# Rescheduled attention score pipeline, per-head loading of the PEER query weights, and a new ScalarE order in the PEER stage

A Trainium2 kernel in raw Bass, reviewed for correctness before it was run.

## The reference

~~~python
import math
import jax, jax.numpy as jnp
from jax import lax
import numpy as np
D_MODEL = 1024
BATCH = 1
SEQ = 1024
DEPTH = 1
DA_QK_DIM = 64
DA_V_DIM = 2 * DA_QK_DIM
DA_WIDTH = D_MODEL // 2
DA_HEADS = DA_WIDTH // DA_V_DIM
DA_QK_COLS = 2 * DA_HEADS * DA_QK_DIM
ROPE_DIM = DA_QK_DIM // 4
ROPE_THETA = 500000.0
Q_BLOCK = 128
ML_WIDTH = D_MODEL // 2
ML_HEADS = 4
ML_HEAD_DIM = ML_WIDTH // ML_HEADS
ML_CONV = 5
ML_CHUNK = 64
STAB_INIT = -1e30
N_BRANCH = 2
IN_SPLIT_SIZES = (DA_QK_COLS, DA_QK_COLS, DA_WIDTH,
                  ML_WIDTH, ML_WIDTH, ML_WIDTH, ML_WIDTH, 4 * ML_HEADS,
                  N_BRANCH * D_MODEL)
IN_COLS = sum(IN_SPLIT_SIZES)
N_KEYS = 128
N_EXPERTS = N_KEYS * N_KEYS
PEER_HEADS = 8
PEER_QDIM = 256
PEER_TOPK = 16
PEER_TOK_BLOCK = 128
DN_ALPHA = (2 * DEPTH) ** 0.25
DN_BETA = (8 * DEPTH) ** -0.25
LN_EPS = 1e-5
kernel_name = "hybrid_diffattn_mlstm_peer_encoder"
def layer_norm(x, g, b):
    xf = x.astype(jnp.float32)
    mu = xf.mean(-1, keepdims=True)
    var = jnp.square(xf - mu).mean(-1, keepdims=True)
    return ((xf - mu) * lax.rsqrt(var + LN_EPS) * g.astype(jnp.float32)
            + b.astype(jnp.float32)).astype(x.dtype)
def rms_norm(x, g):
    xf = x.astype(jnp.float32)
    y = xf * lax.rsqrt(jnp.mean(xf * xf, -1, keepdims=True) + LN_EPS)
    return (y * g.astype(jnp.float32)).astype(x.dtype)
def head_layer_norm(x, g):
    xf = x.astype(jnp.float32)
    mu = xf.mean(-1, keepdims=True)
    var = jnp.square(xf - mu).mean(-1, keepdims=True)
    y = (xf - mu) * lax.rsqrt(var + LN_EPS)
    return y.reshape(x.shape[:-2] + (-1,)) * g.astype(jnp.float32)
def partial_rope(t, cos, sin):
    half = ROPE_DIM // 2
    c = cos[None, :, None, None, :]
    s = sin[None, :, None, None, :]
    t1 = t[..., :half].astype(jnp.float32)
    t2 = t[..., half:ROPE_DIM].astype(jnp.float32)
    rot = jnp.concatenate([t1 * c - t2 * s, t2 * c + t1 * s], -1).astype(t.dtype)
    return jnp.concatenate([rot, t[..., ROPE_DIM:]], -1)
def diff_attention(q, k, v, lam_params, subln_g, lambda_init):
    B, S, H, _, Dq = q.shape
    lp = lam_params.astype(jnp.float32)
    lam = jnp.exp(jnp.sum(lp[0] * lp[1])) - jnp.exp(jnp.sum(lp[2] * lp[3])) + lambda_init
    nb = S // Q_BLOCK
    qb = (q * (Dq ** -0.5)).reshape(B, nb, Q_BLOCK, H, 2, Dq).transpose(1, 0, 3, 4, 2, 5)
    kh = k.transpose(0, 2, 3, 1, 4)
    vh = v.transpose(0, 2, 1, 3)
    def block(qblk):
        s = jnp.einsum('bhmqd,bhmkd->bhmqk', qblk, kh,
                       preferred_element_type=jnp.float32)
        p = jax.nn.softmax(s, axis=-1)
        a = p[:, :, 0] - lam * p[:, :, 1]
        return jnp.einsum('bhqk,bhkd->bhqd', a.astype(vh.dtype), vh)
    o = lax.map(block, qb)
    o = o.transpose(1, 0, 3, 2, 4).reshape(B, S, H, -1)
    o = rms_norm(o, subln_g) * (1.0 - lambda_init)
    return o.reshape(B, S, -1)
def mlstm_chunkwise(q, k, v, i_pre, log_f):
    B, H, S, D = q.shape
    nc = S // ML_CHUNK
    to_chunks = lambda t: jnp.moveaxis(t.reshape(B, H, nc, ML_CHUNK, *t.shape[3:]), 2, 0)
    qc, kc, vc = to_chunks(q), to_chunks(k), to_chunks(v)
    ic = to_chunks(i_pre)
    bc = jnp.cumsum(to_chunks(log_f), axis=-1)
    causal_in_chunk = jnp.tril(jnp.ones((ML_CHUNK, ML_CHUNK), bool))
    def step(carry, inp):
        C, n, m = carry
        qj, kj, vj, ij, bj = inp
        bL = bj[..., -1]
        dmat = jnp.where(causal_in_chunk, bj[..., :, None] - bj[..., None, :] + ij[..., None, :], -jnp.inf)
        inter = bj + m[..., None]
        m_row = jnp.maximum(inter, dmat.max(-1))
        w_inter = jnp.exp(inter - m_row)
        s = jnp.einsum('bhjd,bhld->bhjl', qj, kj) * jnp.exp(dmat - m_row[..., None])
        num = w_inter[..., None] * jnp.einsum('bhjd,bhde->bhje', qj, C) + jnp.einsum('bhjl,bhle->bhje', s, vj)
        den = w_inter * jnp.einsum('bhjd,bhd->bhj', qj, n) + s.sum(-1)
        h = num / jnp.maximum(jnp.abs(den), jnp.exp(-m_row))[..., None]
        g = bL[..., None] - bj + ij
        m_new = jnp.maximum(bL + m, g.max(-1))
        a = jnp.exp(bL + m - m_new)
        wk = jnp.exp(g - m_new[..., None])
        C = a[..., None, None] * C + jnp.einsum('bhl,bhld,bhle->bhde', wk, kj, vj)
        n = a[..., None] * n + jnp.einsum('bhl,bhld->bhd', wk, kj)
        return (C, n, m_new), h
    init = (jnp.zeros((B, H, D, D), jnp.float32), jnp.zeros((B, H, D), jnp.float32),
            jnp.full((B, H), STAB_INIT, jnp.float32))
    _, hs = lax.scan(step, init, (qc, kc, vc, ic, bc))
    return jnp.moveaxis(hs, 0, 2).reshape(B, H, S, D)
def depthwise_conv_centred(x, w, b):
    pad = (w.shape[0] - 1) // 2
    y = lax.conv_general_dilated(x, w[:, None, :].astype(x.dtype), window_strides=(1,),
                                 padding=[(pad, pad)], dimension_numbers=('NWC', 'WIO', 'NWC'),
                                 feature_group_count=x.shape[-1])
    return y + b
def mlstm_branch(ml_q, ml_k, ml_v, ml_o, ml_g, conv_w, conv_b, gate_b, norm_g):
    B, S, _ = ml_q.shape
    qk = jax.nn.silu(depthwise_conv_centred(jnp.concatenate([ml_q, ml_k], -1), conv_w, conv_b))
    q, k = jnp.split(qk.astype(jnp.float32), 2, axis=-1)
    heads = lambda t: t.reshape(B, S, ML_HEADS, ML_HEAD_DIM).transpose(0, 2, 1, 3)
    q, k, v = heads(q), heads(k) * (ML_HEAD_DIM ** -0.5), heads(ml_v.astype(jnp.float32))
    gates = (ml_g.astype(jnp.float32).reshape(B, S, 4, ML_HEADS)
             + gate_b.astype(jnp.float32)).transpose(2, 0, 3, 1)
    i_fw, f_fw, i_bw, f_bw = gates[0], gates[1], gates[2], gates[3]
    h_fw = mlstm_chunkwise(q, k, v, i_fw, jax.nn.log_sigmoid(f_fw))
    flip = lambda t: jnp.flip(t, axis=2)
    h_bw = flip(mlstm_chunkwise(flip(q), flip(k), flip(v), flip(i_bw), flip(jax.nn.log_sigmoid(f_bw))))
    h = (h_fw + h_bw).transpose(0, 2, 1, 3)
    h = head_layer_norm(h, norm_g) * jax.nn.sigmoid(ml_o.astype(jnp.float32))
    return h.astype(ml_q.dtype)
def peer(x, w_q, sub_keys, u_tab, v_tab):
    B, S, D = x.shape
    T = B * S
    xt = x.reshape(T, D)
    q = (xt @ w_q).reshape(T, PEER_HEADS, 2, PEER_QDIM // 2)
    s = jnp.einsum('thpd,pnd->thpn', q, sub_keys, preferred_element_type=jnp.float32)
    sc, idx = lax.top_k(s, PEER_TOPK)
    cand = (sc[:, :, 0, :, None] + sc[:, :, 1, None, :]).reshape(T, PEER_HEADS, -1)
    cand_idx = (idx[:, :, 0, :, None] * N_KEYS + idx[:, :, 1, None, :]).reshape(T, PEER_HEADS, -1)
    top_sc, top_pos = lax.top_k(cand, PEER_TOPK)
    experts = jnp.take_along_axis(cand_idx, top_pos, axis=-1)
    gates = jax.nn.softmax(top_sc, axis=-1)
    nb = T // PEER_TOK_BLOCK
    def block(args):
        xb, eb, gb = args
        act = jax.nn.gelu(jnp.einsum('ted,td->te', u_tab[eb], xb), approximate=False)
        return jnp.einsum('te,ted->td', gb * act, v_tab[eb])
    y = lax.map(block, (xt.reshape(nb, PEER_TOK_BLOCK, D),
                        experts.reshape(nb, PEER_TOK_BLOCK, -1),
                        gates.reshape(nb, PEER_TOK_BLOCK, -1).astype(x.dtype)))
    return y.reshape(B, S, D)
def setup_inputs(seed: int = 0) -> dict:
    key = jax.random.key(seed)
    ks = jax.random.split(key, 20)
    L, D = DEPTH, D_MODEL
    nrm = lambda k, shape, scale: jax.random.normal(k, shape, jnp.float32) * scale
    fbias = jnp.linspace(3.0, 6.0, ML_HEADS, dtype=jnp.float32)
    zb = jnp.zeros((ML_HEADS,), jnp.float32)
    gate_base = jnp.stack([zb, fbias, zb, fbias])[None]
    return {
        "x": nrm(ks[0], (BATCH, SEQ, D), 1.0),
        "w_in": nrm(ks[1], (L, D, IN_COLS), D ** -0.5),
        "da_lambda": nrm(ks[2], (L, 4, DA_QK_DIM), 0.1),
        "da_subln_g": 1.0 + nrm(ks[3], (L, DA_V_DIM), 0.02),
        "ml_conv_w": nrm(ks[4], (L, ML_CONV, 2 * ML_WIDTH), ML_CONV ** -0.5),
        "ml_conv_b": nrm(ks[5], (L, 2 * ML_WIDTH), 0.02),
        "ml_gate_b": gate_base + nrm(ks[6], (L, 4, ML_HEADS), 0.1),
        "ml_norm_g": 1.0 + nrm(ks[7], (L, ML_WIDTH), 0.02),
        "w_branch_attn": nrm(ks[8], (L, DA_WIDTH, D), DA_WIDTH ** -0.5),
        "w_branch_mlstm": nrm(ks[9], (L, ML_WIDTH, D), ML_WIDTH ** -0.5),
        "w_out": nrm(ks[10], (L, D, D), DN_BETA * D ** -0.5),
        "ln1_g": 1.0 + nrm(ks[11], (L, D), 0.02),
        "ln1_b": nrm(ks[12], (L, D), 0.02),
        "peer_w_q": nrm(ks[13], (L, D, PEER_HEADS * PEER_QDIM), D ** -0.5),
        "peer_sub_keys": nrm(ks[14], (L, 2, N_KEYS, PEER_QDIM // 2), (PEER_QDIM // 2) ** -0.5),
        "peer_u": nrm(ks[15], (L, N_EXPERTS, D), D ** -0.5),
        "peer_v": nrm(ks[16], (L, N_EXPERTS, D), DN_BETA),
        "ln2_g": 1.0 + nrm(ks[17], (L, D), 0.02),
        "ln2_b": nrm(ks[18], (L, D), 0.02),
    }
def reference(x, w_in, da_lambda, da_subln_g, ml_conv_w, ml_conv_b, ml_gate_b, ml_norm_g,
              w_branch_attn, w_branch_mlstm, w_out, ln1_g, ln1_b,
              peer_w_q, peer_sub_keys, peer_u, peer_v, ln2_g, ln2_b):
    B, S, D = x.shape
    split_at = [int(c) for c in np.cumsum(IN_SPLIT_SIZES)[:-1]]
    pos = jnp.arange(S, dtype=jnp.float32)
    inv_freq = ROPE_THETA ** (-jnp.arange(0, ROPE_DIM, 2, dtype=jnp.float32) / ROPE_DIM)
    ang = pos[:, None] * inv_freq[None, :]
    cos, sin = jnp.cos(ang), jnp.sin(ang)
    for l in range(DEPTH):
        lambda_init = 0.8 - 0.6 * math.exp(-0.3 * l)
        proj = x @ w_in[l]
        da_q, da_k, da_v, ml_q, ml_k, ml_v, ml_o, ml_g, br_g = jnp.split(proj, split_at, axis=-1)
        qa = partial_rope(da_q.reshape(B, S, DA_HEADS, 2, DA_QK_DIM), cos, sin)
        ka = partial_rope(da_k.reshape(B, S, DA_HEADS, 2, DA_QK_DIM), cos, sin)
        va = da_v.reshape(B, S, DA_HEADS, DA_V_DIM)
        y_attn = diff_attention(qa, ka, va, da_lambda[l], da_subln_g[l], lambda_init)
        y_mlstm = mlstm_branch(ml_q, ml_k, ml_v, ml_o, ml_g, ml_conv_w[l], ml_conv_b[l],
                               ml_gate_b[l], ml_norm_g[l])
        gates = jax.nn.sigmoid(br_g.reshape(B, S, N_BRANCH, D))
        merged = gates[:, :, 0] * (y_attn @ w_branch_attn[l]) + gates[:, :, 1] * (y_mlstm @ w_branch_mlstm[l])
        x = layer_norm(DN_ALPHA * x + (merged @ w_out[l]).astype(x.dtype), ln1_g[l], ln1_b[l])
        y_peer = peer(x, peer_w_q[l], peer_sub_keys[l], peer_u[l], peer_v[l])
        x = layer_norm(DN_ALPHA * x + y_peer.astype(x.dtype), ln2_g[l], ln2_b[l])
    return x
_drawn_inputs = setup_inputs
def setup_inputs(seed=0):
    import zlib
    import numpy as np
    out = dict(_drawn_inputs(seed))
    spreads = {}
    factors = {'da_subln_g': 3.19, 'ml_conv_b': 4.164, 'ml_norm_g': 4.091, 'ln2_g': 2.875, 'ln2_b': 2.903}
    for name, (base, spread) in spreads.items():
        noise = np.random.default_rng([zlib.crc32(name.encode()), seed]).standard_normal(out[name].shape)
        drawn = base * np.exp(spread * noise) if base else spread * noise
        out[name] = __import__('jax').numpy.asarray(drawn.astype(out[name].dtype))
    for name, factor in factors.items():
        out[name] = (out[name] * factor).astype(out[name].dtype)
    return out
~~~

## The kernel before

This version passed the check below.

Parts that the change does not touch are left out, as marked.

~~~python
import math
import numpy as np
import concourse.bass as bass
from concourse import mybir
from contextlib import ExitStack
F32 = mybir.dt.float32
U32 = mybir.dt.uint32
ALU = mybir.AluOpType
ACT = mybir.ActivationFunctionType
AX = mybir.AxisListType
P = 128
SEQ = 1024
D_MODEL = 1024
TILES = SEQ // P
KT = D_MODEL // P
HALF = 512
N_KEYS = 128
TOPK = 16
PEER_HEADS = 8
LN_EPS = 1e-5
DN_ALPHA = 2 ** 0.25
NEG = -3.0e38
def at_least(engine, sem, value):
    if not (isinstance(value, int) and value <= 0):
        engine.wait_ge(sem, value)
class Chain:
    def __init__(self, engine, sem, passed=None):
        self.engine, self.sem, self.passed, self.start, self.n = engine, sem, passed, 0, 0
    def mark(self, instruction):
        instruction.then_inc(self.sem, 1)
        self.n += 1
    def wait(self):
        self.engine.wait_ge(self.sem, self.start + self.n)
    def step(self, instruction):
        self.mark(instruction)
        self.wait()
    def step_apart(self, instruction):
        self.step(instruction)
        self.engine.sem_inc(self.passed, 1)
U_RING = 8
V_RING = 8
DIAG_RING = 4
ROUTES = 4
DVE_FINISH_STEPS = 6
def peer_stage(nc, ctx, consts, x1t, x1_rows, w_q_dram, keys_t_dram, u_dram, v_dram, ln2_g_dram, ln2_b_dram, out_dram, prefetch=None):
    def sb(name, shape, dt=F32):
        return ctx.enter_context(nc.sbuf_tensor(name, shape, dt))
    def ps(name, shape, dt=F32):
        return ctx.enter_context(nc.psum_tensor(name, shape, dt))
    def sem(name):
        return ctx.enter_context(nc.semaphore(name))
    ident, iota16 = consts["ident"], consts["iota16"]
    w_q = sb("w_q", [P, KT, 2 * PEER_HEADS * P])
    keys_t = sb("keys_t", [P, 2, N_KEYS])
    ln2_g = sb("ln2_g", [P, D_MODEL])
    ln2_b = sb("ln2_b", [P, D_MODEL])
    x_next = sb("x_next", [P, D_MODEL])
    x_tile = sb("x_tile", [P, D_MODEL])
    resid = sb("resid", [P, D_MODEL])
    u_rows = [sb(f"u_rows{r}", [P, D_MODEL]) for r in range(U_RING)]
# ... lines 61 to 75 left out
    neg_max = sb("neg_max", [P, ROUTES])
    gate_e = sb("gate_e", [P, ROUTES, TOPK])
    gate_z = sb("gate_z", [P, ROUTES])
    gate_r = sb("gate_r", [P, ROUTES])
    dots = sb("dots", [P, ROUTES, TOPK])
    gelu = sb("gelu", [P, ROUTES, TOPK])
    weight = sb("weight", [P, ROUTES, TOPK])
    diag = sb("diag", [P, DIAG_RING, P])
    stats = sb("stats", [P, 2, 6])
    mean_var = sb("mean_var", [P, 2])
    rstd = sb("rstd", [P, 2])
    q_ps = ps("q_ps", [P, 2, P])
    score_ps = [ps(f"score_ps{r}", [P, 2, N_KEYS]) for r in range(2)]
    y_ps = [ps(f"y_ps{r}", [P, HALF]) for r in range(2)]
    weights_in = sem("d_weights_in")
    ln_in = sem("d_ln_in")
    x_in = sem("d_x_in")
    x_taken = sem("d_x_taken")
    q_ready = sem("d_q_ready")
    q_copied = sem("d_q_copied")
    scored = sem("d_scored")
    scores_read = sem("d_scores_read")
    routed = sem("d_routed")
    topped = sem("d_topped")
    gated = sem("d_gated")
    u_in = [sem(f"d_u_in{r}") for r in range(U_RING)]
    v_in = [sem(f"d_v_in{r}") for r in range(V_RING)]
    u_read = sem("d_u_read")
    gelu_done = sem("d_gelu_done")
    weighed = sem("d_weighed")
    diag_done = sem("d_diag_done")
# ... lines 107 to 110 left out
    normed = sem("d_normed")
    stored = sem("d_stored")
    dve_chain = sem("d_dve_chain")
    dve_passed, pool_passed = sem("d_dve_passed"), sem("d_pool_passed")
    SLOTS = PEER_HEADS * TOPK
    def all_tiles(tile_program, engine):
        tile_program(0, True, False)
        with engine.Fori(1, TILES - 1) as tile:
            tile_program(tile, False, False)
        tile_program(TILES - 1, False, True)
    with nc.Block() as block:
        @block.sync
        def _(sp):
            sp.dma_start(x_next[:, :], x1_rows[0:P, :]).then_inc(x_in, 16)
            sp.dma_start(keys_t[:, :, :], keys_t_dram.rearrange("h d n -> d h n")).then_inc(weights_in, 16)
            if prefetch is None:
                for k in range(KT):
                    sp.dma_start(w_q[:, k, :], w_q_dram[k * P:(k + 1) * P, :]).then_inc(weights_in, 16)
            sp.dma_start(ln2_g[:, :], ln2_g_dram.partition_broadcast(P)).then_inc(ln_in, 16)
            sp.dma_start(ln2_b[:, :], ln2_b_dram.partition_broadcast(P)).then_inc(ln_in, 16)
            def tile_program(tile, first, last):
                if not last:
                    sp.wait_ge(x_taken, tile + 1)
                    sp.dma_start(x_next[:, :], x1_rows[bass.ds((tile + 1) * P, P), :]).then_inc(x_in, 16)
                if not first:
                    sp.wait_ge(normed, tile)
                    sp.dma_start(out_dram[bass.ds((tile - 1) * P, P), :], resid[:, :]).then_inc(stored, 16)
            all_tiles(tile_program, sp)
            sp.wait_ge(normed, TILES)
            sp.dma_start(out_dram[(TILES - 1) * P:TILES * P, :], resid[:, :]).then_inc(stored, 16)
            sp.wait_ge(stored, 16 * TILES)
        @block.gpsimd
        def _(pool):
            def gather(rows, landed, table, route, slot):
                pool.sem_inc(pool_passed, 1)
                nc.gpsimd.indirect_dma_start(
                    rows[:, :], None, table, bass.IndirectOffsetOnAxis(ap=expert[route][:, slot:slot + 1], axis=0)
                ).then_inc(landed, 16)
            def gather_u(tile, h):
                pool.wait_ge(routed, tile * PEER_HEADS + h + 1)
                for s in range(TOPK):
                    at_least(pool, u_read, tile * SLOTS + h * TOPK + s - U_RING + 1)
                    gather(u_rows[s % U_RING], u_in[s % U_RING], u_dram, h % ROUTES, s)
            def gather_v(tile, h):
                for s in range(TOPK):
                    at_least(pool, v_summed, tile * SLOTS + h * TOPK + s - V_RING + 1)
                    gather(v_rows[s % V_RING], v_in[s % V_RING], v_dram, h % ROUTES, s)
            def tile_program(tile, first, last):
                for h in range(PEER_HEADS):
                    if h + 1 < PEER_HEADS:
                        gather_u(tile, h + 1)
                    elif not last:
                        gather_u(tile + 1, 0)
                    gather_v(tile, h)
            gather_u(0, 0)
            all_tiles(tile_program, pool)
        @block.tensor
        def _(pe):
            def score(tile, h):
                n = tile * PEER_HEADS + h
                at_least(pe, q_copied, n)
                for p in range(2):
                    for k in range(KT):
                        last = nc.tensor.matmul(q_ps[:, p, :], w_q[:, k, (2 * h + p) * P:(2 * h + p + 1) * P],
                                                x1t[:, k, bass.ds(tile * P, P)], start=(k == 0), stop=(k == KT - 1))
                last.then_inc(q_ready, 1)
                pe.wait_ge(q_copied, n + 1)
                at_least(pe, scores_read, n - 1)
                for p in range(2):
                    last = nc.tensor.matmul(score_ps[h % 2][:, p, :], q_t[:, p, :], keys_t[:, p, :],
                                            start=True, stop=True)
                last.then_inc(scored, 1)
            def sum_v(tile, h):
                for s in range(TOPK):
                    n = tile * SLOTS + h * TOPK + s
                    pe.wait_ge(diag_done, n + 1)
                    use = tile * (SLOTS // V_RING) + (h * TOPK + s) // V_RING + 1
                    pe.wait_ge(v_in[s % V_RING], use * 16)
                    for c in range(2):
                        last = nc.tensor.matmul(y_ps[c][:, :], diag[:, s % DIAG_RING, :],
                                                v_rows[s % V_RING][:, c * HALF:(c + 1) * HALF],
                                                start=(h == 0 and s == 0), stop=(h == PEER_HEADS - 1 and s == TOPK - 1))
                    last.then_inc(v_summed, 1)
            def tile_program(tile, first, last):
                for h in range(PEER_HEADS):
                    if h + 2 < PEER_HEADS:
                        score(tile, h + 2)
                    elif not last:
                        score(tile + 1, h + 2 - PEER_HEADS)
                    if h == 0:
                        at_least(pe, y_read, tile)
                    sum_v(tile, h)
            pe.wait_ge(weights_in, 16 * (1 if prefetch is not None else 1 + KT))
            if prefetch is not None:
                pe.wait_ge(*prefetch)
            score(0, 0)
            score(0, 1)
            all_tiles(tile_program, pe)
        @block.scalar
        def _(act):
            def copy_queries(tile, h):
                n = tile * PEER_HEADS + h
                act.wait_ge(q_ready, n + 1)
                at_least(act, scored, n)
                nc.scalar.activation(q_t[:, :, :], q_ps[:, :, :], ACT.Copy).then_inc(q_copied, 1)
            def exponentials(tile, h):
                r = h % ROUTES
                act.wait_ge(topped, tile * PEER_HEADS + h + 1)
                nc.scalar.activation(gate_e[:, r, :], top[:, r, :], ACT.Exp, bias=neg_max[:, r:r + 1],
                                     accum_out=gate_z[:, r:r + 1]).then_inc(gated, 1)
            def tile_program(tile, first, last):
                for h in range(PEER_HEADS):
                    r = h % ROUTES
                    n = tile * SLOTS + h * TOPK
                    if h + 2 < PEER_HEADS:
                        copy_queries(tile, h + 2)
                    elif not last:
                        copy_queries(tile + 1, h + 2 - PEER_HEADS)
                    act.wait_ge(u_read, n + TOPK)
                    nc.scalar.activation(gelu[:, r, :], dots[:, r, :], ACT.Gelu).then_inc(gelu_done, 1)
                    if h + 1 < PEER_HEADS:
                        exponentials(tile, h + 1)
                    elif not last:
                        exponentials(tile + 1, 0)
                    if h == 0 and not first:
                        root(tile - 1)
                    act.wait_ge(weighed, tile * PEER_HEADS + h + 1)
                    for s in range(TOPK):
                        at_least(act, v_summed, n + s - DIAG_RING + 1)
                        nc.scalar.activation(diag[:, s % DIAG_RING, :], ident[:, :], ACT.Copy,
                                             scale=weight[:, r, s:s + 1]).then_inc(diag_done, 1)
            def root(tile):
                act.wait_ge(var_ready, tile + 1)
                nc.scalar.activation(rstd[:, 1:2], rstd[:, 0:1], ACT.Sqrt).then_inc(std_ready, 1)
            copy_queries(0, 0)
            copy_queries(0, 1)
            exponentials(0, 0)
            all_tiles(tile_program, act)
            root(TILES - 1)
        @block.vector
        def _(dve):
            v = nc.vector
            def topk(chain, tile, h):
                n = tile * PEER_HEADS + h
                r = h % ROUTES
                dve.wait_ge(scored, n + 1)
# ... lines 257 to 283 left out
                chain.step_apart(v.max(top[:, r, 8:16], cand_rest[:, :]))
                v.tensor_scalar(neg_max[:, r:r + 1], top[:, r, 0:1], -1.0, None, ALU.mult).then_inc(topped, 1)
                chain.step(v.max_index(top_pos[:, 8:16], top[:, r, 8:16], cand_rest[:, :]))
                v.tensor_scalar(pos_half[:, 0, :], top_pos[:, :], 4, None, ALU.logical_shift_right)
                chain.step(v.tensor_scalar(pos_half[:, 1, :], top_pos[:, :], 15, None, ALU.bitwise_and))
                chain.step(v.tensor_copy(pos_half_f[:, :, :], pos_half[:, :, :]))
                for p in range(2):
# ... lines 291 to 308 left out
            def weigh(chain, tile, h):
                r = h % ROUTES
                n = tile * PEER_HEADS + h
                dve.wait_ge(gated, n + 1)
                chain.step(v.reciprocal(gate_r[:, r:r + 1], gate_z[:, r:r + 1]))
# ... lines 314 to 316 left out
            def finish(chain, tile):
# ... lines 318 to 326 left out
                chain.step(v.bn_aggr(mean_var[:, :], stats[:, :, :].rearrange("p a b -> p (a b)")))
                v.tensor_scalar(rstd[:, 0:1], mean_var[:, 1:2], LN_EPS, None, ALU.add).then_inc(var_ready, 1)
                dve.wait_ge(std_ready, tile + 1)
                chain.step(v.reciprocal(rstd[:, 0:1], rstd[:, 1:2]))
# ... lines 331 to 334 left out
            def x_start(chain, tile, first):
                if not first:
                    at_least(dve, stored, (tile - 1) * 16)
                    chain.step(v.tensor_scalar(resid[:, :], x_tile[:, :], DN_ALPHA, None, ALU.mult))
                dve.wait_ge(x_in, (tile + 1) * 16)
                v.tensor_copy(x_tile[:, :], x_next[:, :]).then_inc(x_taken, 1)
                dve.wait_ge(x_taken, tile + 1)
            def tile_program(tile, first, last):
                chain.n = 0 if not first else chain.n
                if not first:
                    chain.start = first_steps + (tile - 1) * (first_steps - routed_steps + DVE_FINISH_STEPS)
                x_start(chain, tile, first)
                for h in range(PEER_HEADS):
                    dot(tile, h)
                    if h + 1 < PEER_HEADS:
                        topk(chain, tile, h + 1)
                    elif not last:
                        topk(chain, tile + 1, 0)
                    if h == 0 and not first:
                        finish(chain, tile - 1)
                    weigh(chain, tile, h)
# ... lines 356 to 364 left out
            at_least(dve, stored, (TILES - 1) * 16)
            chain.step(v.tensor_scalar(resid[:, :], x_tile[:, :], DN_ALPHA, None, ALU.mult))
            finish(chain, TILES - 1)
DA_HEADS = 4
DA_DIM = 64
ROPE_HALF = 8
ROPE_THETA = 500000.0
BIG = 1.0e30
ML_HEADS = 4
ML_DIM = 128
CONV = 5
PAD = (CONV - 1) // 2
LAMBDA_INIT = 0.8 - 0.6 * math.exp(0.0)
WIDTH = 512
COL_DA_Q, COL_DA_K, COL_DA_V, COL_ML_Q, COL_ML_K, COL_ML_V, COL_ML_O = (WIDTH * i for i in range(7))
COL_GATES = 7 * WIDTH
COL_BRANCH = COL_GATES + 4 * ML_HEADS
class Stage:
    def __init__(self, nc, ctx, name):
        self.nc, self.ctx, self.name = nc, ctx, name
    def sb(self, name, shape, dt=F32):
        return self.ctx.enter_context(self.nc.sbuf_tensor(f"{self.name}_{name}", shape, dt))
    def ps(self, name, shape, dt=F32):
        return self.ctx.enter_context(self.nc.psum_tensor(f"{self.name}_{name}", shape, dt))
    def sem(self, name):
        return self.ctx.enter_context(self.nc.semaphore(f"{self.name}_{name}"))
def project_stage(nc, st, consts, x_t, ml, qkv, dram):
# ... lines 392 to 398 left out
    ROT = 3
# ... lines 400 to 443 left out
    with nc.Block() as block:
        @block.sync
        def _(sp):
# ... lines 447 to 453 left out
            for name in ("ident", "iota16", "cos", "sin", "mask", "pick"):
                sp.dma_start(consts[name][tuple(slice(None) for _ in consts[name].shape)], dram[name]).then_inc(small_in, 16)
            for i, col in enumerate(blocks):
                if i >= 2:
# ... lines 458 to 466 left out
        SMALL = 16 * 10
        @block.tensor
        def _(pe):
            pe.wait_ge(x_in, 16 * KT)
            pe.wait_ge(small_in, SMALL)
            started = set()
            for i, (kind, which, engine) in enumerate(units):
                bank = banks[i % 8]
                if i >= 8:
                    pe.wait_ge(act_copied if units[i - 8][2] == "act" else dve_copied, emptied(i - 8))
                b = block_of(kind, which)
                if b is not None and b not in started:
# ... lines 479 to 503 left out
        def _(act):
            silus = 0
            def silu(c):
                act.wait_ge(convolved, c + 1)
                dst = (ml["q_t"] if c < 4 else ml["k_t"])[:, c % 4, :]
                nc.scalar.activation(dst, dst, ACT.Silu).then_inc(silu_done, 1)
            act.wait_ge(small_in, SMALL)
            for i, (kind, which, engine) in enumerate(units):
# ... lines 512 to 520 left out
                if kind == "conv":
# ... lines 522 to 524 left out
                    nc.scalar.activation(x_pad[c % 2][:, PAD + half * WIDTH:PAD + (half + 1) * WIDTH], bank[:, :],
                                         ACT.Copy).then_inc(act_copied, 1)
                elif kind == "rope":
                    n = rope_order.index(which)
                    if n >= ROT:
                        turned_unit = units.index(("turn", rope_order[n - ROT], "dve"))
                        act.wait_ge(filled, turned_unit + 1)
                    nc.scalar.activation(rot[n % ROT][:, :], bank[:, :], ACT.Copy).then_inc(act_copied, 1)
                elif kind == "v":
                    nc.scalar.activation(qkv["v"][:, which, :], bank[:, :], ACT.Copy).then_inc(act_copied, 1)
                elif kind == "ml_o":
                    nc.scalar.activation(ml["o"][:, which, :], bank[:, :], ACT.Sigmoid).then_inc(act_copied, 1)
                if kind == "v":
# ... lines 538 to 541 left out
        def _(dve):
# ... lines 543 to 547 left out
            for i, (kind, which, engine) in enumerate(units):
                bank = banks[i % 8]
                if kind == "conv" and which[1] == 1:
                    c = which[0]
                    dve.wait_ge(act_copied, acts[i])
                    y = (ml["q_t"] if c < 4 else ml["k_t"])[:, c % 4, :]
                    row = x_pad[c % 2]
                    chain.step(v.tensor_scalar(y, row[:, 0:SEQ], conv_w[:, c, 0:1], conv_b[:, c:c + 1], ALU.mult, ALU.add))
# ... lines 556 to 560 left out
                if kind == "rope":
# ... lines 562 to 564 left out
                    low, high = q[:, :, 0:ROPE_HALF], q[:, :, ROPE_HALF:2 * ROPE_HALF]
                    cos = consts["cos"][:, which[1], :].unsqueeze(1).to_broadcast([P, 8, ROPE_HALF])
                    sin = consts["sin"][:, which[1], :].unsqueeze(1).to_broadcast([P, 8, ROPE_HALF])
                    for j, (a, b) in enumerate(((low, cos), (high, sin), (high, cos), (low, sin))):
                        last = v.tensor_tensor(turned[:, j, :, :], a, b, ALU.mult)
# ... lines 570 to 576 left out
                if kind == "gates":
                    v.tensor_tensor(ml["gates"][:, :, :], bank[:, 0:TILES * 16].rearrange("p (t g) -> p t g", g=16),
                                    gate_b[:, :].unsqueeze(1).to_broadcast([P, TILES, 16]), ALU.add).then_inc(dve_copied, 1)
                    dve.wait_ge(dve_copied, emptied(i))
                    chain.step(v.tensor_scalar(log_tmp[:, 0, :, :, :], forget, -1.0, None, ALU.mult))
                    v.tensor_tensor(log_tmp[:, 0, :, :, :], log_tmp[:, 0, :, :, :], forget, ALU.min).then_inc(absf_done, 1)
                elif kind == "turn":
                    g, t = which
                    v.tensor_copy((qkv["q_t"] if g == 0 else qkv["k_t"])[:, :, t * P:(t + 1) * P], full(bank, 4)).then_inc(dve_copied, 1)
                elif kind == "ml_v":
                    v.tensor_copy(ml["v"][:, which, :, 0:ML_DIM], full(bank, 4)).then_inc(dve_copied, 1)
            dve.wait_ge(ln_done, 1)
            chain.step(v.scalar_tensor_tensor(forget, forget, 0.0, log_tmp[:, 2, :, :, :], ALU.min, ALU.subtract))
def attention_stage(nc, st, consts, qkv, y_t, dram):
    ident = consts["ident"]
    SCORES, PROBS = 3, 4
    prob = [st.sb(f"prob{r}", [P, SEQ]) for r in range(PROBS)]
# ... lines 594 to 622 left out
    PAIRS = DA_HEADS * TILES
    SCALE = DA_DIM ** -0.5
    with nc.Block() as block:
# ... lines 626 to 630 left out
        def _(pe):
            def scores(n, m):
                u = 2 * n + m
                h, t = n // TILES, n % TILES
                at_least(pe, exped, u - SCORES + 1)
                rows = slice(m * DA_DIM, (m + 1) * DA_DIM)
                for half in range(2):
                    last = nc.tensor.matmul(score[u % SCORES][:, half * WIDTH:(half + 1) * WIDTH],
                                            qkv["q_t"][rows, h, t * P:(t + 1) * P],
                                            qkv["k_t"][rows, h, half * WIDTH:(half + 1) * WIDTH], start=True, stop=True)
                last.then_inc(scored, 1)
            def turn(n, half):
                pe.wait_ge(combined, n + 1)
                at_least(pe, turn_copied, 2 * n + half)
                for i in range(4):
                    k = half * 4 + i
                    last = nc.tensor.transpose(turn_ps[:, i, :], prob[(2 * n) % PROBS][:, k * P:(k + 1) * P], ident[:, :])
                last.then_inc(turned, 1)
            scores(0, 0)
            scores(0, 1)
            for n in range(PAIRS):
                if n + 1 < PAIRS:
                    scores(n + 1, 0)
                turn(n, 0)
                if n + 1 < PAIRS:
                    scores(n + 1, 1)
                turn(n, 1)
                at_least(pe, o_copied, n)
                at_least(pe, squared, n)
                for k in range(TILES):
                    if k % 4 == 0:
                        pe.wait_ge(turn_copied, 2 * n + k // 4 + 1)
                    last = nc.tensor.matmul(o_ps[:, 0:P], diff_t[:, k, :], qkv["v"][:, k, (n // TILES) * P:(n // TILES + 1) * P],
                                            start=(k == 0), stop=(k == TILES - 1))
                last.then_inc(summed, 1)
            for t in range(TILES):
                pe.wait_ge(scaled, t + 1)
                at_least(pe, y_copied, t)
                for h in range(DA_HEADS):
                    last = nc.tensor.transpose(turn_ps[:, h, :], o[:, t, h, :], ident[:, :])
                last.then_inc(y_turned, 1)
        @block.scalar
        def _(act):
            def exponentials(n, m):
                u = 2 * n + m
                r = u % PROBS
                act.wait_ge(maxed, u + 1)
                if n >= 2:
                    act.wait_ge(turned, 2 * (n - 1))
                nc.scalar.activation(prob[r][:, :], score[u % SCORES][:, :], ACT.Exp, bias=neg[:, r:r + 1], scale=SCALE,
                                     accum_out=z[:, r:r + 1]).then_inc(exped, 1)
            def copy_turned(n, half):
                act.wait_ge(turned, 2 * n + half + 1)
                if half == 0:
                    at_least(act, summed, n)
                nc.scalar.activation(diff_t[:, 4 * half:4 * half + 4, :], turn_ps[:, :, :], ACT.Copy).then_inc(turn_copied, 1)
            act.wait_ge(lam_sum, 1)
            nc.scalar.activation(lam[:, 2:4], lam[:, 0:2], ACT.Exp).then_inc(lam_exp, 1)
            exponentials(0, 0)
            exponentials(0, 1)
            for n in range(PAIRS):
                if n + 1 < PAIRS:
                    exponentials(n + 1, 0)
                copy_turned(n, 0)
                copy_turned(n, 1)
                if n + 1 < PAIRS:
                    exponentials(n + 1, 1)
                h, t = n // TILES, n % TILES
                act.wait_ge(summed, n + 1)
                nc.scalar.activation(o[:, t, h, :], o_ps[:, 0:P], ACT.Copy).then_inc(o_copied, 1)
                nc.scalar.activation(square[:, :], o_ps[:, 0:P], ACT.Square,
                                     accum_out=sum_sq[:, t, h:h + 1]).then_inc(squared, 1)
            act.wait_ge(meaned, 1)
            nc.scalar.activation(rstd[:, 1, :, :], rstd[:, 0, :, :], ACT.Sqrt).then_inc(rooted, 1)
            for t in range(TILES):
                act.wait_ge(y_turned, t + 1)
                nc.scalar.activation(y_t[:, 0:DA_HEADS, t * P:(t + 1) * P], turn_ps[:, :, :], ACT.Copy,
                                     scale=subln[:, 1:2]).then_inc(y_copied, 1)
        @block.vector
        def _(dve):
            v = nc.vector
            chain = Chain(dve, chain_sem)
            def maximum(n, m):
                u = 2 * n + m
                r = u % PROBS
                dve.wait_ge(scored, u + 1)
                chain.step(v.reduce_max(top[:, r:r + 1], score[u % SCORES][:, :], AX.X))
                at_least(dve, exped, u - PROBS + 1)
                v.tensor_scalar(neg[:, r:r + 1], top[:, r:r + 1], -SCALE, None, ALU.mult).then_inc(maxed, 1)
            dve.wait_ge(small_in, 32)
            for i in range(2):
                last = v.tensor_tensor(lam_prod[:, i, :], lam_in[:, 2 * i, :], lam_in[:, 2 * i + 1, :], ALU.mult)
            chain.step(last)
            v.tensor_reduce(lam[:, 0:2], lam_prod[:, :, :], AX.X, ALU.add).then_inc(lam_sum, 1)
            dve.wait_ge(lam_exp, 1)
            chain.step(v.tensor_tensor(lam[:, 0:1], lam[:, 2:3], lam[:, 3:4], ALU.subtract))
            chain.step(v.tensor_scalar(lam[:, 1:2], lam[:, 0:1], -1.0, -LAMBDA_INIT, ALU.mult, ALU.add))
            v.tensor_scalar(subln[:, 1:2], subln[:, 0:1], 1.0 - LAMBDA_INIT, None, ALU.mult)
            maximum(0, 0)
            maximum(0, 1)
            for n in range(PAIRS):
                if n + 1 < PAIRS:
                    maximum(n + 1, 0)
                a, b = (2 * n) % PROBS, (2 * n + 1) % PROBS
                dve.wait_ge(exped, 2 * n + 2)
                chain.step(v.reciprocal(rz[:, a:a + 2], z[:, a:a + 2]))
                v.tensor_scalar(prob[a][:, :], prob[a][:, :], rz[:, a:a + 1], None, ALU.mult)
                chain.step(v.tensor_scalar(rz[:, b:b + 1], rz[:, b:b + 1], lam[:, 1:2], None, ALU.mult))
                v.scalar_tensor_tensor(prob[a][:, :], prob[b][:, :], rz[:, b:b + 1], prob[a][:, :],
                                       ALU.mult, ALU.add).then_inc(combined, 1)
                if n + 1 < PAIRS:
                    maximum(n + 1, 1)
            dve.wait_ge(o_copied, PAIRS)
            dve.wait_ge(squared, PAIRS)
            v.tensor_scalar(rstd[:, 0, :, :], sum_sq[:, :, :], 1.0 / P, LN_EPS, ALU.mult, ALU.add).then_inc(meaned, 1)
            dve.wait_ge(rooted, 1)
            chain.step(v.reciprocal(rstd[:, 0, :, :], rstd[:, 1, :, :]))
            for t in range(TILES):
                v.tensor_tensor(o[:, t, :, :], o[:, t, :, :], rstd[:, 0, t, :].unsqueeze(2).to_broadcast([P, DA_HEADS, P]),
                                ALU.mult).then_inc(scaled, 1)
def shared(nc, ctx):
    st = Stage(nc, ctx, "all")
    consts = {"ident": st.sb("ident", [P, P]), "iota16": st.sb("iota16", [P, TOPK]),
              "cos": st.sb("cos", [P, TILES, ROPE_HALF]), "sin": st.sb("sin", [P, TILES, ROPE_HALF]),
              "mask": st.sb("mask", [P, 2, P]), "pick": st.sb("pick", [ML_HEADS, ML_HEADS, P])}
    mix_t = st.sb("mix_t", [P, KT, SEQ])
    return consts, mix_t
def shared_ml(nc, ctx):
    st = Stage(nc, ctx, "ml")
    return {"q_t": st.sb("q_t", [P, ML_HEADS, SEQ]), "k_t": st.sb("k_t", [P, ML_HEADS, SEQ]),
            "v": st.sb("v", [P, TILES, ML_HEADS, ML_DIM + 1]), "o": st.sb("o", [P, TILES, WIDTH]),
            "gates": st.sb("gates", [P, TILES, 16])}
def shared_qkv(nc, ctx):
    st = Stage(nc, ctx, "da")
    return {"q_t": st.sb("q_t", [P, DA_HEADS, SEQ]), "k_t": st.sb("k_t", [P, DA_HEADS, SEQ]),
            "v": st.sb("v", [P, TILES, WIDTH])}
def mlstm_stage(nc, st, consts, ml, y_t, dram):
    ident, mask, pick = consts["ident"], consts["mask"], consts["pick"]
    W_RING = 3
    run_max = [st.sb(f"run_max{d}", [ML_HEADS, SEQ]) for d in range(2)]
# ... lines 771 to 773 left out
    with ExitStack() as rows_ctx:
# ... lines 775 to 779 left out
        row_ps = [rows.ps(f"row{r}", [ML_HEADS, SEQ]) for r in range(3)]
        cols_ps = rows.ps("cols", [P, 2, 2, TILES, ML_HEADS])
        g_in, zeroed = rows.sem("g_in"), rows.sem("zeroed")
        turned, copied, ready, back, u_copied, chain_sem = (rows.sem(n) for n in ("turned", "copied", "ready", "back", "u_copied", "chain"))
        with nc.Block() as block:
# ... lines 785 to 813 left out
            def _(dve):
                v = nc.vector
                chain = Chain(dve, chain_sem)
                for g in range(4):
                    dve.wait_ge(turned, g + 1)
                    dst = (i_row if g % 2 == 0 else f_row)[g // 2]
                    v.tensor_copy(dst[:, :], row_ps[g % 3][:, :]).then_inc(copied, 1)
                dve.wait_ge(copied, 4)
                dve.wait_ge(zeroed, 1)
                def along(row, d):
                    return row[:, :] if d == 0 else row[:, ::-1]
                for d in range(2):
                    chain.step(v.tensor_tensor_scan(along(b_row[d], d), along(f_row[d], d), zeros[:, :], 0.0, ALU.add, ALU.add))
# ... lines 827 to 846 left out
    K_SCALE = ML_DIM ** -0.5
    HT = ML_HEADS * TILES
    with nc.Block() as block:
        @block.tensor
        def _(pe):
            def spread(h):
                for i in range(4):
# ... lines 854 to 856 left out
                    nc.tensor.matmul(spread_ps[n % 2][:, :], pick[:, h, :], run_max[d][:, half * WIDTH:(half + 1) * WIDTH],
                                     start=True, stop=True).then_inc(s["spread"], 1)
            def scores(h, i):
                n = h * TILES + i
                at_least(pe, s["applied"], n - 1)
# ... lines 862 to 865 left out
            def sums(h, j):
# ... lines 867 to 871 left out
                for l in range(j, TILES):
                    lhs = diag_b[:, l, :] if l == j else both[:, l, j * P:(j + 1) * P]
                    last = nc.tensor.matmul(h_ps[n % 2][:, 1, :], lhs, ml["v"][:, l, h, :], start=(l == j), stop=(l == TILES - 1))
                last.then_inc(s["summed"], 1)
            spread(0)
            for h in range(ML_HEADS):
                for i in range(TILES):
                    scores(h, i)
                if h + 1 < ML_HEADS:
                    spread(h + 1)
# ... lines 882 to 924 left out
        def _(dve):
# ... lines 926 to 962 left out
            chain.step(last)
            v.tensor_scalar(rstd[:, 0, :, :], mean_var[:, :, :, 1], LN_EPS, None, ALU.add).then_inc(s["std"], 1)
            dve.wait_ge(s["rooted"], 1)
            chain.step(v.reciprocal(rstd[:, 0, :, :], rstd[:, 1, :, :]))
# ... lines 967 to 973 left out
def merge_stage(nc, st, consts, mix_t, dram, x1_rows):
# ... lines 975 to 986 left out
    UNITS = 2 * KT
    with nc.Block() as block:
# ... lines 989 to 1005 left out
        def _(pe):
            pe.wait_ge(x_in, 16 * KT)
            for n in range(UNITS):
                c, half = n // 2, n % 2
# ... lines 1010 to 1056 left out
    with nc.Block() as block:
        @block.sync
        def _(sp):
# ... lines 1060 to 1065 left out
            for t in range(TILES):
                sp.wait_ge(normed, t + 1)
                sp.dma_start(x1_rows[t * P:(t + 1) * P, :], r_row[t % 2]).then_inc(stored[t % 2], 16)
                if t + 2 < TILES:
                    sp.dma_start(x_row[t % 2], dram["x"][(t + 2) * P:(t + 3) * P, :]).then_inc(xr[t % 2], 16)
# ... lines 1071 to 1073 left out
        def _(pe):
            def turn(t):
                pe.wait_ge(normed, t + 1)
                for half in range(2):
# ... lines 1078 to 1082 left out
                    last.then_inc(turned, 1)
            pe.wait_ge(out_in, 16 * KT)
            for t in range(TILES):
                at_least(pe, read, t - 1)
# ... lines 1087 to 1104 left out
        def _(dve):
# ... lines 1106 to 1108 left out
            for t in range(TILES):
# ... lines 1110 to 1123 left out
                chain.step(v.bn_aggr(mean_var[:, :], stats[:, :, :].rearrange("p a b -> p (a b)")))
                v.tensor_scalar(rstd[:, 0:1], mean_var[:, 1:2], LN_EPS, None, ALU.add).then_inc(var_done, 1)
                dve.wait_ge(rooted, t + 1)
                chain.step(v.reciprocal(rstd[:, 0:1], rstd[:, 1:2]))
                chain.step(v.tensor_scalar(r, r, mean_var[:, 0:1], rstd[:, 0:1], ALU.subtract, ALU.mult))
                chain.step(v.tensor_tensor(r, r, ln_g, ALU.mult))
                v.tensor_tensor(r, r, ln_b, ALU.add).then_inc(normed, 1)
def layer_program(nc, dram, u_table, v_table, x1_rows, out_rows):
    with ExitStack() as ctx:
        consts, mix_t = shared(nc, ctx)
# ... lines 1134 to 1165 left out
def kernel(**inputs):
# ... lines 1167 to 1195 left out
    for name, value in laid.items():
        arrays[f"in_{name}"] = np.ascontiguousarray(value)
        dram[name] = nc.dram_tensor(f"in_{name}", value.shape, F32, kind="ExternalInput").ap()
    x1_rows = nc.dram_tensor("x1_rows", (SEQ, D_MODEL), F32, kind="Internal").ap()
    out_rows = nc.dram_tensor("out_rows", (SEQ, D_MODEL), F32, kind="ExternalOutput").ap()
# ... lines 1201 to 1204 left out
~~~

## The change

The change lets work start earlier and keeps engines from waiting on each other. The PEER query weight is loaded in eight per-head column slices, each with its own semaphore, so the first heads can be scored before the whole matrix has landed; the unused `prefetch` path goes away. In the PEER stage ScalarE runs the Gelu and the gate exponentials before it copies the queries two heads ahead. In attention, scores, maxima and exponentials run one map further ahead, with three maps issued before the loop, so the three-deep score ring stays full.

~~~diff
--- before.py
+++ after.py
@@ -41,9 +41,9 @@
 V_RING = 8
 DIAG_RING = 4
 ROUTES = 4
 DVE_FINISH_STEPS = 6
-def peer_stage(nc, ctx, consts, x1t, x1_rows, w_q_dram, keys_t_dram, u_dram, v_dram, ln2_g_dram, ln2_b_dram, out_dram, prefetch=None):
+def peer_stage(nc, ctx, consts, x1t, x1_rows, w_q_dram, keys_t_dram, u_dram, v_dram, ln2_g_dram, ln2_b_dram, out_dram):
     def sb(name, shape, dt=F32):
         return ctx.enter_context(nc.sbuf_tensor(name, shape, dt))
     def ps(name, shape, dt=F32):
         return ctx.enter_context(nc.psum_tensor(name, shape, dt))
@@ -87,8 +87,9 @@
     q_ps = ps("q_ps", [P, 2, P])
     score_ps = [ps(f"score_ps{r}", [P, 2, N_KEYS]) for r in range(2)]
     y_ps = [ps(f"y_ps{r}", [P, HALF]) for r in range(2)]
     weights_in = sem("d_weights_in")
+    w_q_in = [sem(f"d_w_q_in{h}") for h in range(PEER_HEADS)]
     ln_in = sem("d_ln_in")
     x_in = sem("d_x_in")
     x_taken = sem("d_x_taken")
     q_ready = sem("d_q_ready")
@@ -122,11 +123,12 @@
         @block.sync
         def _(sp):
             sp.dma_start(x_next[:, :], x1_rows[0:P, :]).then_inc(x_in, 16)
             sp.dma_start(keys_t[:, :, :], keys_t_dram.rearrange("h d n -> d h n")).then_inc(weights_in, 16)
-            if prefetch is None:
-                for k in range(KT):
-                    sp.dma_start(w_q[:, k, :], w_q_dram[k * P:(k + 1) * P, :]).then_inc(weights_in, 16)
+            w_q_view = w_q_dram.rearrange("(k p) n -> p k n", p=P)
+            for h in range(PEER_HEADS):
+                cols = slice(2 * h * P, 2 * (h + 1) * P)
+                sp.dma_start(w_q[:, :, cols], w_q_view[:, :, cols]).then_inc(w_q_in[h], 16)
             sp.dma_start(ln2_g[:, :], ln2_g_dram.partition_broadcast(P)).then_inc(ln_in, 16)
             sp.dma_start(ln2_b[:, :], ln2_b_dram.partition_broadcast(P)).then_inc(ln_in, 16)
             def tile_program(tile, first, last):
                 if not last:
@@ -167,8 +169,10 @@
         @block.tensor
         def _(pe):
             def score(tile, h):
                 n = tile * PEER_HEADS + h
+                if isinstance(tile, int) and tile == 0:
+                    pe.wait_ge(w_q_in[h], 16)
                 at_least(pe, q_copied, n)
                 for p in range(2):
                     for k in range(KT):
                         last = nc.tensor.matmul(q_ps[:, p, :], w_q[:, k, (2 * h + p) * P:(2 * h + p + 1) * P],
@@ -199,11 +203,9 @@
                         score(tile + 1, h + 2 - PEER_HEADS)
                     if h == 0:
                         at_least(pe, y_read, tile)
                     sum_v(tile, h)
-            pe.wait_ge(weights_in, 16 * (1 if prefetch is not None else 1 + KT))
-            if prefetch is not None:
-                pe.wait_ge(*prefetch)
+            pe.wait_ge(weights_in, 16)
             score(0, 0)
             score(0, 1)
             all_tiles(tile_program, pe)
         @block.scalar
@@ -221,18 +223,18 @@
             def tile_program(tile, first, last):
                 for h in range(PEER_HEADS):
                     r = h % ROUTES
                     n = tile * SLOTS + h * TOPK
-                    if h + 2 < PEER_HEADS:
-                        copy_queries(tile, h + 2)
-                    elif not last:
-                        copy_queries(tile + 1, h + 2 - PEER_HEADS)
                     act.wait_ge(u_read, n + TOPK)
                     nc.scalar.activation(gelu[:, r, :], dots[:, r, :], ACT.Gelu).then_inc(gelu_done, 1)
                     if h + 1 < PEER_HEADS:
                         exponentials(tile, h + 1)
                     elif not last:
                         exponentials(tile + 1, 0)
+                    if h + 2 < PEER_HEADS:
+                        copy_queries(tile, h + 2)
+                    elif not last:
+                        copy_queries(tile + 1, h + 2 - PEER_HEADS)
                     if h == 0 and not first:
                         root(tile - 1)
                     act.wait_ge(weighed, tile * PEER_HEADS + h + 1)
                     for s in range(TOPK):
@@ -647,14 +649,15 @@
                     last = nc.tensor.transpose(turn_ps[:, i, :], prob[(2 * n) % PROBS][:, k * P:(k + 1) * P], ident[:, :])
                 last.then_inc(turned, 1)
             scores(0, 0)
             scores(0, 1)
+            scores(1, 0)
             for n in range(PAIRS):
                 if n + 1 < PAIRS:
-                    scores(n + 1, 0)
+                    scores(n + 1, 1)
                 turn(n, 0)
-                if n + 1 < PAIRS:
-                    scores(n + 1, 1)
+                if n + 2 < PAIRS:
+                    scores(n + 2, 0)
                 turn(n, 1)
                 at_least(pe, o_copied, n)
                 at_least(pe, squared, n)
                 for k in range(TILES):
@@ -687,15 +690,16 @@
             act.wait_ge(lam_sum, 1)
             nc.scalar.activation(lam[:, 2:4], lam[:, 0:2], ACT.Exp).then_inc(lam_exp, 1)
             exponentials(0, 0)
             exponentials(0, 1)
+            exponentials(1, 0)
             for n in range(PAIRS):
-                if n + 1 < PAIRS:
-                    exponentials(n + 1, 0)
                 copy_turned(n, 0)
-                copy_turned(n, 1)
                 if n + 1 < PAIRS:
                     exponentials(n + 1, 1)
+                copy_turned(n, 1)
+                if n + 2 < PAIRS:
+                    exponentials(n + 2, 0)
                 h, t = n // TILES, n % TILES
                 act.wait_ge(summed, n + 1)
                 nc.scalar.activation(o[:, t, h, :], o_ps[:, 0:P], ACT.Copy).then_inc(o_copied, 1)
                 nc.scalar.activation(square[:, :], o_ps[:, 0:P], ACT.Square,
@@ -727,11 +731,10 @@
             chain.step(v.tensor_scalar(lam[:, 1:2], lam[:, 0:1], -1.0, -LAMBDA_INIT, ALU.mult, ALU.add))
             v.tensor_scalar(subln[:, 1:2], subln[:, 0:1], 1.0 - LAMBDA_INIT, None, ALU.mult)
             maximum(0, 0)
             maximum(0, 1)
+            maximum(1, 0)
             for n in range(PAIRS):
-                if n + 1 < PAIRS:
-                    maximum(n + 1, 0)
                 a, b = (2 * n) % PROBS, (2 * n + 1) % PROBS
                 dve.wait_ge(exped, 2 * n + 2)
                 chain.step(v.reciprocal(rz[:, a:a + 2], z[:, a:a + 2]))
                 v.tensor_scalar(prob[a][:, :], prob[a][:, :], rz[:, a:a + 1], None, ALU.mult)
@@ -739,8 +742,10 @@
                 v.scalar_tensor_tensor(prob[a][:, :], prob[b][:, :], rz[:, b:b + 1], prob[a][:, :],
                                        ALU.mult, ALU.add).then_inc(combined, 1)
                 if n + 1 < PAIRS:
                     maximum(n + 1, 1)
+                if n + 2 < PAIRS:
+                    maximum(n + 2, 0)
             dve.wait_ge(o_copied, PAIRS)
             dve.wait_ge(squared, PAIRS)
             v.tensor_scalar(rstd[:, 0, :, :], sum_sq[:, :, :], 1.0 / P, LN_EPS, ALU.mult, ALU.add).then_inc(meaned, 1)
             dve.wait_ge(rooted, 1)
~~~

## The check

The check is the build for the chip, then a run in the instruction-level simulator with its race detector on. The run must end, and the outputs must be finite and agree with the reference within bounds. The ways it can end:

A. it passes
B. a data race: two accesses to the same memory (SBUF, PSUM or DRAM) that nothing orders, a PSUM bank conflict among them
C. a semaphore race: a wait that different increments can meet, or an increment or clear that is not ordered with a wait and can change what the wait sees
D. deadlock or hang: instructions wait on each other for ever, whether the build finds the cycle, the simulator stops, or the run times out
E. NaN or inf turns up in an output or on the way
F. wrong values: finite, but they differ from the reference by more than the check allows
G. a read of memory that was never written or still holds another tile's data, or an access out of bounds
H. the build refuses the kernel: no space, an operand or instruction that the hardware rules do not allow, or a check of the builder such as low-precision accumulation
I. the chip stops the program with an error

## The review, before the run

**Attention, order of increments.** With u = 2n + m, TensorE, VectorE and ScalarE each issue u = 0, 1, 2 before the loop. In trip n each then issues u = 2n+3 and u = 2n+4. The guards `n + 1 < PAIRS` and `n + 2 < PAIRS` end this at u = 63, which gives 64 increments each of `scored`, `maxed` and `exped`, in order. Waits on absolute counts keep their meaning.

**Score ring (3 slots).** `at_least(pe, exped, u - SCORES + 1)` covers exponential u-3, the last reader of the slot. That exponential itself waited for `maxed`, so the reduce_max is covered too.

**Probability ring (4 slots).** `exponentials(n + 2, 0)` overwrites `prob[(2n) % 4]`, which `turn(n, 0)` and `turn(n, 1)` read. It waits for `turned` ≥ 2(n+1), so both transposes are finished. `exponentials(n + 1, 1)` overwrites pair n-1's second map. Its wait, `turned` ≥ 2n, implies `combined` ≥ n. The three early exponentials are first uses.

**`z`, `rz`, `neg`, `top`.** `z` is rewritten only behind that same `turned` wait, hence after the reciprocal. `neg` is guarded by `exped` ≥ u-3, which covers exponential u-4.

**Attention, deadlock in trip n.**
- `scores(n+1,1)` needs `exped` ≥ 2n+1; exponential 2n was issued in ScalarE's trip n-2.
- `turn(n,0)` needs `combined` n+1, hence exponential 2n+1 from ScalarE's trip n-1.
- `exponentials(n+1,1)` needs the maximum VectorE makes right after `combined`, from scores issued before `turn(n,0)`.
- `turn(n,1)` needs only `copy_turned(n,0)`, which precedes that exponential.
- `exponentials(n+2,0)` needs `scores(n+2,0)`, issued before `turn(n,1)`.

No cycle exists. `turn_ps`, `diff_t` and `o_ps` keep their old waits.

**PEER weights.** `"(k p) n -> p k n"` puts row k·128+p at partition p, block k, as the old per-k copies did. Head h reads columns `(2h+p)*P`, exactly its slice `2hP:2(h+1)P`. Each `w_q_in[h]` has one DMA and a wait for 16. `score(0, h)` runs for all eight heads with a Python tile of 0: two before the loop, six in the first trip. The `isinstance` test therefore drops no first use. Later tiles follow on the same engine. `weights_in` now counts only the keys, and its wait is 16.

The slices are disjoint in bytes, though each DMA strides through the whole row. TensorE reads one slice while others land, which is a race only for a detector that uses bounding ranges. The contiguous run is 1 KiB. Eight more semaphores bring this stage to about 48 by the visible names and the waits on omitted ones, below the 256 on the core, of which some are reserved.

**PEER ScalarE order.** The new edges are gelu(h) → copy(h+2) and exp(h+1) → copy(h+2). `score(h+2)` now holds TensorE until both have run.
- gelu(h) needs dot(h). Its gathers follow `gather_v(h-2)`, which needs `sum_v(h-2)`, already behind TensorE.
- exp(h+1) needs topk(h+1), hence `score(h+1)`, finished in trip h-1.
- At a tile boundary, `finish(tile-1)` needs `sum_v(tile-1, 7)`. That sits behind `score(tile, 1)`, whose copy is in ScalarE's trip 7 after exp(tile, 0). That exponential needs `score(tile, 0)` from trip 6.
- `root(tile-1)` still follows copy(tile, 2), so TensorE's `score(tile, 2)` is not held by it.

Gelu, exponentials and diagonals keep their relative order, so the four-deep routes are guarded as before. `q_ps` and `q_t` keep the waits on `q_copied` and `scored`. VectorE's program in this stage is unchanged, so the step counts behind `chain.start` still hold.

**Numerics.** Every compute operation and its operands are unchanged; only their order moved. No buffer is read sooner than its writer's semaphore.

**Least trust.** The caller of `peer_stage` is not shown and is not in the diff. If it still passed `prefetch`, the build would stop. `w_q` is allocated inside the stage, so an outside prefetch into it is unlikely. Next comes the longer TensorE stall in `score`, closed above.

Chances: A 92%, B 2%, C 1%, D 2%, E 0.3%, F 0.7%, G 0.5%, H 1.4%, I 0.1%.

Forecast: A

## The result

The version passed the check.

## Which parts matter

Each of these was run through the same check:

- the change without its part at lines 45 to 45 (from `def peer_stage(nc, ctx, consts, x1t, x1_rows, w_q_dram, keys_t_dram, u`) of the kernel before: passed the check

## Why

The run ended and the outputs agreed. The explanation below comes from the printed lines; the slips named are not run.

**Attention, VectorE against TensorE.** On TensorE, `turn(n, 0)` stands before `scores(n + 2, 0)` and waits for `combined` ≥ n+1. On VectorE, the instruction that raises `combined` stands before `maximum(n + 2, 0)`, which waits for those scores. Both engines keep the same order, so these two waits make no cycle. Had `maximum(n + 2, 0)` stayed at the top of the trip, where the old `maximum(n + 1, 0)` stood, VectorE would wait for scores that TensorE issues only after `turn(n, 0)`. TensorE would be waiting there for a `combined` that VectorE had not reached: a deadlock.

**Attention, ScalarE.** `copy_turned(n, 0)` stands before `exponentials(n + 2, 0)`. That exponential reuses `prob[(2n) % 4]` and waits for `turned` ≥ 2n+2, hence for `turn(n, 1)`. `turn(n, 1)` needs `turn_copied` ≥ 2n+1, which `copy_turned(n, 0)` supplies. That exponential placed before that copy would have closed a cycle. The overwrite itself is safe because both transposes of pair n are complete by then.

**Rings and counts.** With u = 2n+m, every engine issues u = 0, 1, 2 and then 2n+3 and 2n+4 per trip, up to 63. The absolute waits therefore keep their meaning. `at_least(pe, exped, u - SCORES + 1)` makes `scores(n + 2, 0)` wait for `exped` ≥ 2n+2, met by exponential 2n+1, which ScalarE issues one trip earlier (before the loop for n = 0).

**PEER query copies.** TensorE has `score(tile, h + 2)` before `sum_v(tile, h)`, and the score waits for `q_copied`. ScalarE has `copy_queries(tile, h + 2)` before the diagonal loop. Those diagonals wait on `v_summed`, and with `DIAG_RING = 4` the one at s = 4 needs `v_summed` ≥ n+1, the first slot of `sum_v(tile, h)`. Moving the copy below that loop would have locked the two engines. The change stops above it. Of TensorE's work, the new predecessors, gelu(h) and exp(h+1), need only earlier scores and sums, as far as the printed lines show.

**PEER weights.** `score` for head h reads `(2 * h + p) * P` onward, which lies inside `slice(2 * h * P, 2 * (h + 1) * P)`. All eight heads of tile 0 call `score` with a Python 0, so `isinstance(tile, int) and tile == 0` is true for each first use. Later tiles follow on the same engine. Each `w_q_in[h]` counts one DMA. One shared semaphore with a wait of 16·(h+1) would have been the slip: the Trainium skill's page "DMA: Bandwidth & Descriptors" says a later DMA's early increments can fill the count of an earlier one. `weights_in` now has only the `keys_t` DMA, and its wait fell to 16 with it. Leaving that wait at `16 * (1 + KT)` would have hung TensorE.

**What the runs settle.** The change without the new signature, so with an unused `prefetch=None`, also passes. That edit is tidying only. The full pass shows that the unprinted caller does not supply `prefetch`. The other parts were not run apart, and the bodies of `dot` and most of `topk` are left out. Nothing shown measures speed.

## On a chip

No run on a chip is shown, so real timing is open, including whether the earlier issue gains anything. VectorE's `prob[a]` scaling carries no semaphore of its own. The operation after it, which is waited on, separates it from the read, and the Trainium skill's page "VectorE: DVE Perf Modes" reports that one intervening operation or a semaphore removed the stale reads it measured.

## The review in hindsight

The forecast of A was right. The deciding step was following each engine's trip n in code order: "the maximum VectorE makes right after `combined`, from scores issued before `turn(n,0)`" for attention, and the two new edges into `copy_queries` for the PEER stage.

The review put least trust in the caller of `peer_stage`, which is not printed. The pass closes that: a supplied `prefetch` would not fit the new signature. Its worry about a detector that uses bounding ranges on the strided `w_q` slices also came to nothing, since the race detector reported no fault.

One step was left implicit. The deadlock list says `exponentials(n+2,0)` needs `scores(n+2,0)`, but does not state the wait of that score itself, `exped` ≥ 2n+2. The bullet for `turn(n,0)` already names the exponential that meets it, so the conclusion stands. The figure of about 48 semaphores agrees with a recount of the printed names and the four omitted ones that the code waits on or raises.

## What to carry to other kernels

When a software pipeline is deepened, write each engine's trip as an ordered list and check that every wait is met by an instruction that its own engine can reach without waiting, directly or through a third engine, for the waiter. Check also that each ring's reuse wait still covers every earlier reader and writer of the slot, on whichever engine. When one bulk load becomes several with separate uses, give each its own semaphore, lower the old count to match, and confirm that every first use takes the guarded path.
